# A change to a kernel

A Trainium2 kernel in Tile. Each change is traced through the code before it is run; then its result is given, and at the end why.

## The inputs

From the reference program:

~~~python
D_MODEL = 1024
BATCH = 1
SEQ = 256
DEPTH = 1
CHUNK = 64
Q_BLOCK = 128
MEM_LEN = 256
EPS = 1e-6
DA_HEADS = 4
DA_QK_DIM = D_MODEL // 16
DA_V_DIM = 2 * DA_QK_DIM
DA_QK_COLS = DA_HEADS * 2 * DA_QK_DIM
DA_WIDTH = DA_HEADS * DA_V_DIM
GLA_HEADS = 4
GLA_K_DIM = D_MODEL // 16
GLA_V_DIM = D_MODEL // 8
GLA_QK_COLS = GLA_HEADS * GLA_K_DIM
GLA_WIDTH = GLA_HEADS * GLA_V_DIM
GLA_GATE_RANK = 16
GLA_TAU = 16.0
MIX_WIDTH = DA_WIDTH + GLA_WIDTH
IN_WIDTH = 2 * DA_QK_COLS + DA_WIDTH + 2 * GLA_QK_COLS + 2 * GLA_WIDTH + GLA_GATE_RANK
CROSS_HEADS = 4
CROSS_DIM = D_MODEL // CROSS_HEADS
N_GROUPS = 4
EXPERTS_PER_GROUP = 8
N_EXPERTS = N_GROUPS * EXPERTS_PER_GROUP
TOP_K = 2
D_EXPERT = D_MODEL // 2
EXPERT_BLOCK = 128
HEAD_DIM = 64
MOBA_HEADS = 8
MOBA_BLOCK = 256
MOBA_TOPK = 3
MOBA_Q_CHUNK = 8
DSA_HEADS = 8
DSA_TOPK = 256
DSA_Q_CHUNK = 16
IDX_HEADS = 8
IDX_DIM = 64
X_HEADS = 4
X_HEAD_DIM = 128
ROPE_THETA = 10000.0
RMS_EPS = 1e-6
N_BRANCH = 3
NEG_INF = -jnp.inf
def setup_inputs(seed=0):
    out = dict(first_inputs(seed))
    for name, value in second_inputs(seed + 1).items():
        if name != "x":
            out[name + "_2"] = value
    return out
def setup_inputs(seed=0):
    import zlib
    import numpy as np
    out = dict(_drawn_inputs(seed))
    spreads = {}
    factors = {'da_q_norm': 3.73,
     'lambda_k2': 5.096,
     'da_out_norm': 2.812,
     'gla_gate_b': 3.104,
     'gla_out_norm': 3.799,
     'norm_cross': 8.0,
     'norm_mem': 8.0,
     'cross_q_norm': 8.0,
     'cross_k_norm': 6.621,
     'b_group': 8.0,
     'b_expert': 4.527,
     'g_in_2': 7.54,
     'b_merge_2': 8.0,
     'g_mem_2': 8.0,
     'g_final_2': 2.67}
    for name, (base, spread) in spreads.items():
        noise = np.random.default_rng([zlib.crc32(name.encode()), seed]).standard_normal(out[name].shape)
        drawn = base * np.exp(spread * noise) if base else spread * noise
        out[name] = __import__('jax').numpy.asarray(drawn.astype(out[name].dtype))
    for name, factor in factors.items():
        out[name] = (out[name] * factor).astype(out[name].dtype)
    return out
~~~

## The kernel

This version passes the check below. Parts that the changes do not touch are left out, as marked.

~~~python
from contextlib import ExitStack, nullcontext
import numpy as np
import concourse.bass as bass
import concourse.tile as tile
from concourse import mybir
from concourse._compat import with_exitstack
F32 = mybir.dt.float32
F32R = mybir.dt.float32r
BF = mybir.dt.bfloat16
I32 = mybir.dt.int32
U8 = mybir.dt.uint8
OP = mybir.AluOpType
AF = mybir.ActivationFunctionType
AX = mybir.AxisListType
P = 128
T = 256
D = 1024
PSUM = bass.MemoryType.PSUM
NEG = -1e30
LAM_INIT = 0.8 - 0.6
PRIO = 400
V_MIX, V_CROSS, V_MEM, V_FFN, V_IN2, V_MEM2, V_MERGE = 0, 8, 16, 24, 32, 40, 48
V_DAQ, V_DAK, V_DAO, V_GLAO, V_CQ, V_CK = 72, 73, 74, 75, 76, 78
NVEC = 80
C_ID, C_U, C_IOTA, C_ROW, C_ONE, C_COS, C_SIN, C_CAUS = 0, 128, 256, 320, 321, 449, 577, 705
NCST = 961
M_TRI, M_BLK, M_MSK, M_PAIR = 0, 384, 640, 896
NMX = 898
def shape_constants():
# ... lines 30 to 32 left out
    same = (i[:, None] // 64) == (i[None, :] // 64)
    L = (same & (i[:, None] <= i[None, :])).astype(np.float32)
# ... lines 35 to 58 left out
def tile_layers(ctx: ExitStack, tc: tile.TileContext, A, out, dbg=None, upto=99):
    nc = tc.nc
    V, S, PE, G, SP = nc.vector, nc.scalar, nc.tensor, nc.gpsimd, nc.sync
    R1, R2, R3, UT, K2A, K2B = 5, 6, 1, 8, 26, 31
    REUSE = dict(reuse_waits="tile")
    PAD_SMALL, PAD_MX, PAD_MOE = 96, 224, 96
    const = ctx.enter_context(tc.tile_pool(name="const", bufs=1))
    small = ctx.enter_context(tc.tile_pool(name="small", bufs=4))
    pads = ctx.enter_context(tc.tile_pool(name="pads", bufs=1))
    ring1 = ctx.enter_context(tc.tile_pool(name="ring1", bufs=1))
    utp = ctx.enter_context(tc.tile_pool(name="utp", bufs=1))
    wspf = ctx.enter_context(tc.tile_pool(name="wspf", bufs=1))
    pmm = ctx.enter_context(tc.tile_pool(name="pmm", bufs=4, space=PSUM))
    psm = ctx.enter_context(tc.tile_pool(name="psm", bufs=4, space=PSUM))
    st = {"ring2": None, "n": 0, "wls": [], "floor": 10 ** 9}
    ORDER = "222222uuuu11111uuu3u"
    def unit(dt=F32):
        if st["ring2"] is None:
            return ring1.tile([P, 2048], dt, tag="w1", name="w1", bufs=R1)
        r = ORDER[st["n"] % len(ORDER)]
        st["n"] += 1
        if r == "u":
            return ut((P, 2048), dt)
        if r == "1":
            return ring1.tile([P, 2048], dt, tag="w1", name="w1", bufs=R1)
        if r == "2":
            return st["ring2"].tile([P, 2048], dt, tag="w2", name="w2", bufs=R2)
        return st["ring3"].tile([P, 2048], dt, tag="w3", name="w3", bufs=R3)
    def pad(pool, nbytes):
        G.memset(pool.tile([P, nbytes // 4], F32, name="pad")[:, :1], 0.0)
    def mmp(shape=(P, 512)):
        return pmm.tile(list(shape), F32, tag="mm", name="mm")
    def smp(shape=(P, 512)):
        return psm.tile(list(shape), F32, tag="sm", name="sm")
    def tiny(n, dt=F32):
        return small.tile([P, n], dt, tag=f"t{n}", name=f"t{n}", bufs=8 if n < 32 else 3)
    def k2(shape=(P, 512), dt=F32):
        return st["k2"].tile(list(shape), dt, tag="k2", name="k2")
    def ut(shape=(P, 2048), dt=F32, name="ut"):
        return utp.tile(list(shape), dt, tag="ut", name=name, bufs=UT)
    class InOrder:
        def __init__(self, ps=None):
            self.last = None
            if ps is not None:
                V.memset(ps[(slice(None),) + (0,) * (len(ps.shape) - 2) + (slice(0, 1),)], 0.0)
        def __call__(self, *a, **k):
            with tc.issue_after(self.last.ins) if self.last else nullcontext():
                self.last = PE.matmul(*a, **k)
    def dump(name, ap):
        if dbg is not None and name in dbg:
            SP.dma_start(dbg[name], ap)
    def open_layer(n, k2n, wn):
        st["wsp"] = tc.alloc_tile_pool(name="wsp" + n, bufs=wn, **REUSE)
        st["k2"] = tc.alloc_tile_pool(name="k2" + n, bufs=k2n, **REUSE)
    def close_layer():
        for k in ("k2", "wsp"):
            st[k].release()
    def w_units(W, c0, n, k0, nd, dmas=1, before=None):
        us = []
        for k in range(k0, k0 + nd, 4):
            u = unit()
            v = u[:, :4 * n].rearrange("p (d n) -> p d n", d=4)
            c = 4 // dmas
            for i in range(0, 4, c):
                if before:
                    before(k + i, c)
                SP.dma_start(v[:, i:i + c], W[(k + i) * P:(k + i + c) * P, c0:c0 + n].rearrange("(d p) n -> p d n", p=P))
            us.append(v)
        return us
    pad(pads, PAD_SMALL)
    h = const.tile([P, 2, D], F32, name="h")
    cst = const.tile([P, NCST], F32, name="cst")
# ... lines 131 to 133 left out
    vec = const.tile([P, NVEC], F32, name="vec")
    S.dma_start(vec, A["vecT"])
    xT = ut((P, 8, T), name="xT")
    def load_T(t, src):
        return lambda d, n: SP.dma_start(t[:, d:d + n], src[:, d * T:(d + n) * T].rearrange("p (d t) -> p d t", d=n))
    us = w_units(A["w_in"], 0, 512, 0, 8, 2, load_T(xT, A["xT"]))
    mx = tc.alloc_tile_pool(name="mx", bufs=1, **REUSE)
    open_layer("a", K2A, 2)
    cstm = mx.tile([P, NMX + PAD_MX // 4], F32, name="cstm")[:, :NMX]
    wgr = mx.tile([P, 8, 32], F32, name="wgr")
    gw = mx.tile([P, 256], F32, name="gw")
    gb = mx.tile([P, 256], F32, name="gb")
    wrt = mx.tile([P, 320], F32, name="wrt")
    brt = const.tile([P, 40], F32, name="brt")
    lamv = mx.tile([P, 4, 64], F32, name="lamv")
# ... lines 149 to 153 left out
    U = cst[:, C_U:C_U + P]
    hb = const.tile([P, 26], F32, name="hb")
# ... lines 156 to 158 left out
    junk_a = const.tile([P, 512], BF, name="junk_a")
    def col(i):
        return vec[:, i:i + 1]
    def rsqrt(ss, mul, n, eps=1e-6):
        ss = ss if isinstance(ss, list) else [ss]
        x, y, q = (tiny(n * len(ss)) for _ in range(3))
        for i, v in enumerate(ss):
            xs = x[:, i * n:(i + 1) * n]
            if isinstance(eps, float):
                V.tensor_scalar(xs, v, mul, eps, op0=OP.mult, op1=OP.add)
            else:
                m = eps.shape[1]
                V.scalar_tensor_tensor(xs.rearrange("p (m k) -> p m k", m=m), v.rearrange("p (m k) -> p m k", m=m), mul,
                                       eps[:, :, None].to_broadcast([P, m, n // m]), op0=OP.mult, op1=OP.add)
        G.tensor_scalar(y.bitcast(I32), x.bitcast(I32), -0.5, float(0x5f3759df), op0=OP.mult, op1=OP.add)
        for _ in range(3):
# ... lines 175 to 179 left out
    def rsqrt2(x):
        y, q = tiny(2), tiny(2)
        V.tensor_scalar(y.bitcast(I32), x.bitcast(I32), -0.5, float(0x5f3759df), op0=OP.mult, op1=OP.add)
        for f in (3.0, 12.0, 768.0):
            for c in range(2):
                s = slice(c, c + 1)
                V.scalar_tensor_tensor(q[:, s], y[:, s], y[:, s], x[:, s], op0=OP.mult, op1=OP.mult)
            for c in range(2):
                s = slice(c, c + 1)
                V.scalar_tensor_tensor(y[:, s], q[:, s], f, y[:, s], op0=OP.subtract, op1=OP.mult)
        return y
    def row_ms(src):
        p = tiny(4)
        for b in range(2):
            S.activation(junk_a, src(0, b), AF.Square, scale=1 / 32, accum_out=p[:, 2 * b:2 * b + 1])
            V.scalar_tensor_tensor(junk_a, src(1, b), 1 / 1024, src(1, b), op0=OP.mult, op1=OP.mult,
                                   accum_out=p[:, 2 * b + 1:2 * b + 2])
        return p
    def row_stats(p):
        ss, ev = tiny(2), tiny(2)
        V.scalar_tensor_tensor(ss, p[:, 0:2], 1e-6, p[:, 2:4], op0=OP.add, op1=OP.add)
        G.tensor_scalar(ev, ss, 1e-6, None, op0=OP.mult)
        return rsqrt(ss, 1.0, 2, 0.0), ev
    def rows4(t=None):
        if t is not None:
            return lambda tt, b: t[:, tt, b * 512:(b + 1) * 512]
        ts = [[k2() for _ in range(2)] for _ in range(2)]
        return lambda tt, b: ts[tt][b]
    def load_rows(src):
        r = rows4()
        for tt in range(2):
            for b in range(2):
                SP.dma_start(r(tt, b), src[tt * P:(tt + 1) * P, b * 512:(b + 1) * 512])
        return r
    hss = {}
    def residual(ps, blk, c0=None, n=512):
        c0 = blk * 512 if c0 is None else c0
        for tt in range(2):
            hs = h[:, tt, c0:c0 + n]
            V.tensor_tensor(hs, ps[tt][:, :n], hs, op=OP.add)
        if blk == 0:
            hss["p"] = tiny(8)
        for tt in range(2):
            S.activation(junk_a[:, :n], h[:, tt, c0:c0 + n], AF.Square, scale=1 / 32,
                         accum_out=hss["p"][:, 2 * blk + tt:2 * blk + tt + 1])
        if blk == 2:
            V.tensor_tensor(hss["p"][:, 2:4], hss["p"][:, 2:4], hss["p"][:, 4:6], op=OP.add)
    def h_rs():
        ss = tiny(2)
        V.scalar_tensor_tensor(ss, hss["p"][:, 0:2], 1e-6, hss["p"][:, 2:4], op0=OP.add, op1=OP.add)
        return rsqrt2(ss)
    def scaled(xn, src, rs):
        for b in range(2):
            V.tensor_scalar(xn(0, b), src(0, b), rs[:, 0:1], None, op0=OP.mult)
            S.activation(xn(1, b), src(1, b), AF.Copy, scale=rs[:, 1:2])
        return xn
    def evac_split(hi, lo, ps, g=None):
        if g is None:
            S.activation(hi, ps, AF.Copy)
            V.tensor_tensor(lo, ps, hi.bitcast(F32), op=OP.subtract)
        else:
            st["ev"] = (S.activation(hi, ps, AF.Copy, scale=g),
                        V.scalar_tensor_tensor(lo, ps, g, hi.bitcast(F32), op0=OP.mult, op1=OP.subtract))
    def ut_pair():
        return ut((P, 8, T), F32R, "uh"), ut((P, 8, T), F32R, "ul")
    def feature_major(xn, v0, pair=None, qs=range(4)):
        uh, ul = pair or ut_pair()
        for q in qs:
            ps = smp((P, 2, T))
            for tt in range(2):
                for dd in range(2):
                    d = 2 * q + dd
                    PE.transpose(ps[:, dd, tt * P:(tt + 1) * P], xn(tt, d // 4)[:, d % 4 * P:(d % 4 + 1) * P], ident)
            for dd in range(2):
                d = 2 * q + dd
                evac_split(uh[:, d], ul[:, d], ps[:, dd], col(v0 + d))
        return uh, ul
    hsrc = rows4(h)
    def w_split(src, fill):
        d, n = src.shape[1:]
        if fill:
            wh = wspf.tile([P, d * n], F32R, tag="whf", name="whf", bufs=2)
            wl = wspf.tile([P, d * n], F32R, tag="wlf", name="wlf", bufs=2)
        else:
            wh = st["wsp"].tile([P, d * n], F32R, tag="whm", name="whm")
            wl = st["wsp"].tile([P, d * n], F32R, tag="wlm", name="wlm")
        wh = wh.rearrange("p (d n) -> p d n", d=d)
        wl = wl.rearrange("p (d n) -> p d n", d=d)
        with tc.high_priority(offset=0 if fill else max(0, min(PRIO, tc.cur_priority - st["floor"]))):
# ... lines 269 to 271 left out
        return wh, wl
    def gemm(uT, W, c0, n, form, fill=0, nd=8, ps=None, part=None, us=None, step=None, ends=None, first=None):
        uh, ul = uT
        lo, cnt = part or (0, nd)
        d0, d1 = ends or (0, nd - 1)
        nf = n // P if form == "B" else 0
        if ps is None:
            ps = [mmp((P, 2, T)) for _ in range(nf // 2)] if form == "B" else [mmp() for _ in range(2)]
        at = 0
        if us is None:
            us, at = w_units(W, c0, n, lo, cnt), lo
        step = 1 if fill else step or 2
        for k in range(0, cnt, step):
            if first:
                for dd in range(step):
                    first(lo + k + dd)
            wh, wl = w_split(us[(lo + k - at) // 4][:, (lo + k - at) % 4:(lo + k - at) % 4 + step], fill)
            ds_ = [lo + k + dd for dd in range(step)]
            if form == "A":
                for tt in range(2):
                    for dd, d in enumerate(ds_):
                        o, sl = ps[tt][:, :n], slice(tt * P, (tt + 1) * P)
                        PE.matmul(o, uh[:, d, sl], wh[:, dd], start=d == d0, stop=False)
                        PE.matmul(o, uh[:, d, sl], wl[:, dd], start=False, stop=False)
                        PE.matmul(o, ul[:, d, sl], wh[:, dd], start=False, stop=d == d1)
            else:
                for dd, d in enumerate(ds_):
                    for f in range(nf):
                        o, sl = ps[f // 2][:, f % 2], slice(f * P, (f + 1) * P)
                        PE.matmul(o, wh[:, dd, sl], uh[:, d], start=d == d0 and f % 2 == 0, stop=False,
                                  skip_group_check=True)
                        PE.matmul(o, wh[:, dd, sl], ul[:, d], start=False, stop=False, skip_group_check=True)
                        PE.matmul(o, wl[:, dd, sl], uh[:, d], start=False, stop=d == d1, skip_group_check=True)
        return ps
    class Filler:
        def __init__(self, uT, W, c0, form):
            self.a, self.form, self.ps, self.k = (uT, W, c0), form, None, 0
            self.us = w_units(W, c0, 512, 0, 8)
        def run(self, n=8):
            n = min(n, 8 - self.k)
            self.ps = gemm(*self.a, 512, self.form, fill=1, ps=self.ps, part=(self.k, n), us=self.us)
            self.k += n
    def gemm_res(uT, W, then=None, halves=(0, 1)):
        ps = [None, None]
        for half in halves:
            for blk in range(2):
                ps[blk] = gemm(uT, W, blk * 512, 512, "A", ps=ps[blk], part=(4 * half, 4),
                               ends=(4 * halves[0], 4 * halves[1] + 3))
        for blk in range(2):
            residual(ps[blk], blk)
            if then:
                then(blk)
    W_IN = A["w_in"]
    def split_T(pair, raw, v0):
        return lambda d: evac_split(pair[0][:, d], pair[1][:, d], raw[:, d], col(v0 + d))
# ... lines 327 to 330 left out
        for tt in range(2):
# ... lines 332 to 334 left out
    SP.dma_start(gb, bass.AP(tensor=A["gb"].tensor, offset=A["gb"].offset, ap=[[0, P], [1, 256]]))
# ... lines 336 to 340 left out
    msk = mx.tile([P, 256], U8, name="msk")
# ... lines 342 to 349 left out
    grT = mx.tile([P, T], F32, name="grT")
# ... lines 351 to 360 left out
    for tt in range(2):
# ... lines 362 to 364 left out
        for tt in range(2):
            V.scalar_tensor_tensor(z[:, tt], zps[:, tt], rs1[:, tt:tt + 1], gb, op0=OP.mult, op1=OP.add)
    V.scalar_tensor_tensor(az, z, -1.0, z, op0=OP.mult, op1=OP.max)
    S.activation(az, az, AF.Exp, scale=-1.0)
    S.activation(az, az, AF.Ln, bias=1.0)
# ... lines 370 to 372 left out
    SP.dma_start(lamv, bass.AP(tensor=A["lam"].tensor, offset=A["lam"].offset, ap=[[0, P], [64, 4], [1, 64]]))
# ... lines 374 to 380 left out
    for tt in range(2):
# ... lines 382 to 390 left out
    for tt in range(2):
# ... lines 392 to 401 left out
        for tt in range(2):
            V.tensor_tensor(kn_[tt], dkps[tt].rearrange("p (a b) -> p a b", a=8),
                            rk[:, 8 * tt:8 * tt + 8, None].to_broadcast([P, 8, 64]), op=OP.mult)
    Ub, ones_b = const.tile([P, P], BF, name="Ub"), const.tile([P, P], BF, name="ones_b")
# ... lines 406 to 408 left out
    SP.dma_start(brt, bass.AP(tensor=A["b_rt"].tensor, offset=A["b_rt"].offset, ap=[[0, P], [1, 40]]))
# ... lines 410 to 413 left out
    def mem_T():
        mT.extend(ut_pair())
        for d in range(8):
            split_T(mT, memt, V_MEM)(d)
        mst.extend(row_stats(row_ms(memx)))
# ... lines 419 to 422 left out
    def mem_gemm(i, n=8):
        if i not in mf:
            mf[i] = Filler(mT, A["w_ckv"], i * 512, "A")
        mf[i].run(n)
    def mem_keys(blk):
        ps = mf[blk].ps
        ss4 = tiny(4)
        mkn[blk] = kn_ = [k2((P, 2, 256)) for _ in range(2)]
        for tt in range(2):
            S.activation(kn_[tt].rearrange("p a b -> p (a b)"), ps[tt], AF.Copy)
        for tt in range(2):
            for hh in range(2):
                S.activation(junk_a[:, :256], kn_[tt][:, hh], AF.Square, accum_out=ss4[:, 2 * tt + hh:2 * tt + hh + 1])
        rk = rsqrt(ss4, 1.0 / 256, 4, mst[1])
        for tt in range(2):
            G.tensor_tensor(kn_[tt], kn_[tt], rk[:, 2 * tt:2 * tt + 2, None].to_broadcast([P, 2, 256]), op=OP.mult)
    def mem_keys_T(blk):
        kn_ = mkn[blk]
        for hh in range(2):
            pt = smp((P, 2, T))
            for tt in range(2):
                for cc in range(2):
                    PE.transpose(pt[:, cc, tt * P:(tt + 1) * P], kn_[tt][:, hh, cc * P:(cc + 1) * P],
                                 ident)
            for cc in range(2):
                S.activation(kT[2 * blk + hh][:, cc], pt[:, cc], AF.Copy, scale=col(V_CK + cc))
    def mem_values(blk):
        ps = mf[2 + blk].ps
        if blk == 0:
            vvs.append(ut((P, 4, 512), name="vv"))
        for tt in range(2):
            S.activation(vvs[0][:, 2 * tt + blk], ps[tt], AF.Copy, scale=mst[0][:, tt:tt + 1])
    dkT = []
    for tt in range(2):
        ps = smp((P, 4, P))
# ... lines 458 to 460 left out
        S.activation(x, ps, AF.Copy, scale=col(V_DAK))
        dkT.append(x)
    R1t = mx.tile([P, T], F32, name="R1t")
    ps = smp((P, 2, P))
    for tt in range(2):
# ... lines 466 to 469 left out
    lt = mx.tile([P, 64], F32, name="lt")
# ... lines 471 to 475 left out
    nlam = const.tile([P, 1], F32, name="nlam")
# ... lines 477 to 516 left out
    def diff_pT(tt):
        pT = []
        for kt in range(tt + 1):
            ps = smp((P, 4, P))
            for hd in range(4):
                PE.transpose(ps[:, hd], smt[tt][hd][0][:, kt * P:(kt + 1) * P], ident)
            p = k2((P, 4, P))
            S.activation(p, ps, AF.Copy)
            pT.append(p)
        pTd.append(pT)
# ... lines 527 to 537 left out
    for tt in range(2):
        S.activation(gv[tt], vps2[tt], AF.Copy, scale=rs1[:, tt:tt + 1])
    diff_scores(1)
    aT = [k2((P, 4, P)) for _ in range(2)]
    for tt in range(2):
# ... lines 543 to 555 left out
    for tt in range(2):
        ps = smp((P, 2, P))
# ... lines 558 to 563 left out
    for tt in range(2):
        S.activation(dv[tt], dps[tt], AF.Copy, scale=rs1[:, tt:tt + 1])
# ... lines 566 to 569 left out
        ps = smp((P, 2, P))
# ... lines 571 to 586 left out
    for tt in range(2):
# ... lines 588 to 617 left out
    for tt in range(2):
        ps = smp((P, 4, P))
# ... lines 620 to 627 left out
    for tt in range(2):
        t = k2()
        S.activation(t, gps2[tt], AF.Tanh, scale=hr1[:, tt:tt + 1])
        V.scalar_tensor_tensor(t, t, 1.0, gps2[tt], op0=OP.add, op1=OP.mult)
        gt.append(t)
    for tt in range(2):
# ... lines 634 to 640 left out
    for tt in range(2):
# ... lines 642 to 648 left out
    ch = cl = None
    def cat(b, src, g, tt):
        ps = smp((P, 4, P))
        for hd in range(4):
            PE.transpose(ps[:, hd], src[:, hd], ident)
        sl = (slice(None), slice(4 * b, 4 * b + 4), slice(tt * P, (tt + 1) * P))
        evac_split(ch[sl], cl[sl], ps, g)
    ch, cl = ut_pair()
    for tt in range(2):
        cat(1, og[tt], hb[:, 25:26], tt)
    for tt in range(2):
        cat(0, da[tt], hb[:, 24:25], tt)
    uc = []
    def uc_half(b):
        uc[:] = feature_major(hsrc, V_CROSS, uc or None, range(2 * b, 2 * b + 2))
# ... lines 664 to 672 left out
        ps = gemm(uc, A["w_cq"], blk * 512, 512, "B")
# ... lines 674 to 685 left out
        for tt in range(2):
# ... lines 687 to 696 left out
        for tt in range(2):
# ... lines 698 to 717 left out
    for hd in range(4):
        ps = smp((P, 2, T))
        for tt in range(2):
            for mt in range(2):
                PE.transpose(ps[:, mt, tt * P:(tt + 1) * P], pt_in[hd][tt][:, mt * P:(mt + 1) * P], ident)
        p = wspf.tile([P, 2, T], F32, tag="whf", name="p", bufs=2)
        S.activation(p, ps, AF.Copy)
        ps = smp((P, 2, T))
# ... lines 726 to 733 left out
    def by_chunk(t):
        return lambda tt, d: t[:, tt, d * P:(d + 1) * P]
    def rows_T(xfT, x, b):
        for q in range(2 * b, 2 * b + 2):
            ps = smp((P, 2, T))
            for tt in range(2):
                for dd in range(2):
                    d = 2 * q + dd
                    PE.transpose(ps[:, dd, tt * P:(tt + 1) * P], x(tt, d), ident)
            S.activation(xfT[:, 2 * q], ps[:, 0], AF.Copy, scale=col(V_FFN + 2 * q))
            V.tensor_scalar(xfT[:, 2 * q + 1], ps[:, 1], col(V_FFN + 2 * q + 1), None, op0=OP.mult)
    def logits(b):
        rows_T(xfT, by_chunk(h), b)
        if b == 0:
            lps.append(smp((P, 2, 40)))
        for d in range(4 * b, 4 * b + 4):
            for tt in range(2):
                st["busy"] = PE.matmul(lps[0][:, tt], xfT[:, d, tt * P:(tt + 1) * P], wrt[:, d * 40:(d + 1) * 40],
                                       start=d + tt == 0, stop=d == 7, skip_group_check=True)
    gemm_res((oh, ol), A["w_co"], logits)
    dump("h2", h)
    close_layer()
# ... lines 756 to 758 left out
    moeg = tc.alloc_tile_pool(name="moeg", bufs=1, **REUSE)
    moeb = tc.alloc_tile_pool(name="moeb", bufs=1, **REUSE)
    st["ring3"] = tc.alloc_tile_pool(name="ring3", bufs=1, **REUSE)
    st["ring2"] = tc.alloc_tile_pool(name="ring2", bufs=1, **REUSE)
    def mt(shape, name, dt=F32):
        return moeb.tile([P] + list(shape), dt, name=name)
    def bc(ap, n):
        return ap[:, :, None].to_broadcast([P, 2, n])
    xnt = moeg.tile([P, 2, D], F32, name="xn")
    rs = row_stats(hss["p"])[0]
    for b in range(2):
        for tt in range(2):
            S.activation(rows4(xnt)(tt, b), hsrc(tt, b), AF.Copy, scale=rs[:, tt:tt + 1])
    xn = by_chunk(xnt)
    idle = smp()
    for i in range(3):
        with tc.issue_after(st["busy"].ins):
            st["busy"] = PE.matmul(idle, ident, cst[:, :512], start=True, stop=True)
    lg = mt([2, 40], "lg")
    for tt in range(2):
# ... lines 779 to 784 left out
    for tt in range(2):
# ... lines 786 to 790 left out
    for tt in range(2):
        V.max(top[:, tt], mle[:, tt])
    V.tensor_copy(vale[:, :, :2], top[:, :, :2])
    for tt in range(2):
        V.match_replace(ml2[:, tt], vale[:, tt], mle[:, tt], 1e37)
    M = mt([2, 32], "M", BF)
    V.tensor_scalar(M, ml2, 1e36, None, op0=OP.is_gt)
    pps = smp((P, 2, 32))
    with tc.issue_after(st["busy"].ins):
        PE.matmul(pps[:, 0], Ub, M[:, 0], start=True, stop=True)
    PE.matmul(pps[:, 1], ones_b, M[:, 0], start=True, stop=False)
# ... lines 802 to 805 left out
    def gather(q, half):
        if half == 0:
            Dm = moeg.tile([P, 2, 4, 32], F32, tag="Dm", name="Dm", bufs=2)
# ... lines 809 to 811 left out
            sel[q] = (Dm, moeg.tile([P, 8, P], F32, tag="xg", name="xg", bufs=2))
        Dm, xg = sel[q]
        for d0 in (4 * half, 4 * half + 2):
# ... lines 815 to 819 left out
            V.tensor_scalar(xg[:, d0], ps[:, 0], col(V_FFN + d0), None, op0=OP.mult)
            S.activation(xg[:, d0 + 1], ps[:, 1], AF.Copy, scale=col(V_FFN + d0 + 1))
    gather(0, 0)
    eg, se, pg = mt([2, 4], "eg"), mt([2], "se"), mt([2], "pg")
    V.tensor_tensor(eg, lg[:, :, :4], vals[:, :, 0:1].to_broadcast([P, 2, 4]), op=OP.subtract)
    S.activation(eg, eg, AF.Exp)
    V.tensor_reduce(se, eg, axis=AX.X, op=OP.add)
    gate, den = mt([2, 32], "gate"), mt([2], "den")
    V.tensor_tensor(gate, mle, vale[:, :, 0:1].to_broadcast([P, 2, 32]), op=OP.subtract)
    S.activation(gate, gate, AF.Exp)
    V.tensor_tensor(gate, gate, M, op=OP.mult)
    V.tensor_reduce(den, gate, axis=AX.X, op=OP.add)
    V.tensor_tensor(den, den, se, op=OP.mult)
    V.reciprocal(pg, den)
    V.tensor_tensor(gate, gate, bc(pg, 32), op=OP.mult)
    V.tensor_scalar(over, pos, 32.5, None, op0=OP.is_gt)
    V.tensor_tensor(over, over, gate, op=OP.mult)
    cps = smp((P, 64))
    for tt in range(2):
        PE.matmul(cps[:32, 0:1], M[:, tt], ones_b[:, :1], start=tt == 0, stop=tt == 1)
    flag = moeb.tile([32, 1], F32, name="flag")
    V.tensor_scalar(flag, cps[:32, 0:1], 32.5, None, op0=OP.is_gt)
    cps = smp((P, 64))
    PE.matmul(cps[:32, 0:1], U[:32, :32], flag, start=True, stop=True)
    ohr = moeb.tile([32, 32], F32, name="ohr")
    V.tensor_scalar(ohr, iota[:32], cps[:32, 0:1], flag, op0=OP.is_equal, op1=OP.mult)
    cps = smp((P, 64))
    PE.matmul(cps[:1, :32], cst[:32, C_ROW:C_ROW + 1], ohr, start=True, stop=True)
    PE.matmul(cps[:1, 32:33], flag, ones[:32, :1], start=True, stop=True)
    lst = moeb.tile([1, 33], I32, name="lst")
    pad(moeb, PAD_MOE)
    V.tensor_copy(lst, cps[:1, :33])
    loads, loaded = [], []
    def chained():
        return tc.issue_after(st["dma"].ins) if 0 < len(loaded) < len(ORDER) else nullcontext()
    def add_gu(q, k):
        def go(g, j):
            u = unit().rearrange("p (d n) -> p d n", d=4)
            with chained():
                st["dma"] = SP.dma_start(u, A[g][4 * q + j, 4 * k * P:(4 * k + 4) * P, :].rearrange("(p d) n -> p d n", p=P))
            return [u]
        loads.extend([lambda g=g, j=j: go(g, j) for g in ("w_e_gate", "w_e_up") for j in range(4)])
    PARTS = ((0, 512), (512, 256), (768, 256))
    def add_dn(q, k, fine):
        def src(j):
            return A["w_e_down"][4 * q + j, 2 * k * P:2 * (k + 1) * P, :].rearrange("(p c) n -> p (c n)", p=P)
        def go(j):
            u = unit()
            with chained():
                st["dma"] = SP.dma_start(u, src(j))
            return [u]
        def go_fine():
            us = [unit() for _ in range(4)]
            for c0, n in PARTS:
                for j in range(4):
                    SP.dma_start(us[j][:, 2 * c0:2 * (c0 + n)], src(j)[:, 2 * c0:2 * (c0 + n)])
            return us
        loads.extend([go_fine] if fine else [lambda j=j: go(j) for j in range(4)])
    for q in range(8):
        for k in range(2):
            add_gu(q, k)
        for k in range(2):
            add_dn(q, k, fine=q == 7 and k == 1)
    def fetch(n):
        while len(loaded) < n:
            loaded.extend(loads.pop(0)())
    def weights(n):
        st["i"] += n
        fetch(st["i"])
        return loaded[st["i"] - n:st["i"]]
    st["i"] = 0
    fetch(len(ORDER))
    def silu_mul(o, gp, up, t):
        S.activation(t, gp, AF.Tanh, scale=0.5)
        V.scalar_tensor_tensor(t, t, 1.0, gp, op0=OP.add, op1=OP.mult)
        V.scalar_tensor_tensor(o, t, 0.5, up, op0=OP.mult, op1=OP.mult)
    def experts(q):
        Dm, xg = sel[q]
        gp, up = mmp(), mmp()
        for k in range(2):
            for g, ps in enumerate((gp, up)):
                us = weights(4)
                for dd in range(4):
                    d = 4 * k + dd
                    for j in range(4):
                        PE.matmul(ps[32 * j:32 * j + 32], xg[:, d, 32 * j:32 * j + 32], us[j][:, dd],
                                  start=d == 0, stop=d == 7, tile_position=(0, 32 * j))
                if q == 0 and k == g == 0:
# ... lines 908 to 910 left out
        t = wspf.tile([P, 512], F32, tag="whf", name="mt", bufs=2)
        silu_mul(t, gp, up, t)
        ps = smp((P, 4, P))
        for c in range(4):
            PE.transpose(ps[:, c], t[:, c * P:(c + 1) * P], ident)
        hT = moeg.tile([P, 4, P], F32, tag="hT", name="hT", bufs=1)
        S.activation(hT, ps, AF.Copy)
        V.tensor_tensor(Dm, Dm, gate[:, :, 4 * q:4 * q + 4, None].to_broadcast([P, 2, 4, 32]), op=OP.mult)
        ps = smp((P, 2, P))
        for tt in range(2):
            PE.transpose(ps[:, tt], Dm[:, tt].rearrange("p e s -> p (e s)"), ident)
        DT = moeg.tile([P, 2, P], F32, tag="DT", name="DT", bufs=1)
        V.tensor_copy(DT, ps)
        parts = PARTS if q == 7 else ((0, 512), (512, 512))
        dn = [mmp() for _ in parts]
        def down(us, k, cc, b):
            c = 2 * k + cc
            c0, n = parts[b]
            for j in range(4):
                w = us[j][:, 2 * c0:2 * (c0 + n)].rearrange("p (b c n) -> p c b n", c=2, n=256 if c0 else 512)[:, cc]
                PE.matmul(dn[b][32 * j:32 * j + 32, :n], hT[:, c, 32 * j:32 * j + 32], w, start=c == 0, stop=c == 3,
                          tile_position=(0, 32 * j))
        def rows(b):
            c0, n = parts[b]
            o = wspf.tile([P, 512], F32, tag="wlf", name="eo", bufs=2)
            S.activation(o[:, :n // 2], dn[b][:, :n // 2], AF.Copy)
            V.tensor_copy(o[:, n // 2:n], dn[b][:, n // 2:n])
            ps = []
            for tt in range(2):
                ps.append(smp())
                PE.matmul(ps[tt][:, :n], DT[:, tt], o[:, :n], start=True, stop=True)
            if q == 7:
                residual(ps, b, c0, n)
                u2r[:] = feature_major(hsrc, V_IN2, u2r or None, range(c0 // 256, (c0 + n) // 256))
            else:
                for tt in range(2):
                    hs = h[:, tt, c0:c0 + n]
                    V.tensor_tensor(hs, ps[tt], hs, op=OP.add)
        if q < 7:
            for k in range(2):
                us = weights(4)
                for cc in range(2):
                    for b in range(2):
                        down(us, k, cc, b)
            for b in range(2):
                rows(b)
        else:
            us = [weights(4), weights(4)]
            for b in range(3):
                for k in range(2):
                    for cc in range(2):
                        down(us[k], k, cc, b)
                rows(b)
    def overflow():
        xfT = ut((P, 8, T), name="xfo")
        ow = moeg.tile([P, 2, 512], F32, tag="xg", name="ow", bufs=2)
        hd_ = [wspf.tile([P, 2, T], F32, tag="wlf", name="eo", bufs=2) for _ in range(2)]
        for t in [xfT, ow] + hd_:
            G.memset(t[:, 0, :1], 0.0)
        n_over = nc.values_load(lst[0:1, 32:33], min_val=0, max_val=15)
        with tc.If(n_over > 0, preferred_fallthrough_block=False):
            with tc.For_i(0, n_over, 1) as i:
                e = nc.values_load(lst[0:1, bass.ds(i, 1)], min_val=0, max_val=31)
                for b in range(2):
                    rows_T(xfT, xn, b)
                gc = mt([2], "gc")
                V.tensor_copy(gc, over[:, :, bass.ds(e, 1)].rearrange("p a b -> p (a b)"))
                pss = [[mmp((P, 2, T)) for _ in range(2)] for _ in range(2)]
                for g, W in enumerate((A["w_e_gate"], A["w_e_up"])):
                    for k in range(4):
                        G.dma_start(ow, W[bass.ds(e, 1), (k // 2) * 512:(k // 2) * 512 + 512, :]
                                     .rearrange("o (p d) n -> p (o d) n", p=P)[:, k % 2 * 2:k % 2 * 2 + 2])
                        for dd in range(2):
                            d = 2 * k + dd
                            for c in range(4):
                                PE.matmul(pss[g][c // 2][:, c % 2], ow[:, dd, c * P:(c + 1) * P], xfT[:, d],
                                          start=d == 0 and c % 2 == 0, stop=d == 7, skip_group_check=True)
                for f in range(2):
                    silu_mul(hd_[f], pss[0][f], pss[1][f], hd_[f])
                dn = [[mmp() for _ in range(2)] for _ in range(2)]
                for c in range(4):
                    w = A["w_e_down"][bass.ds(e, 1), c // 2 * T:(c // 2 + 1) * T, :].rearrange("o (p c) n -> p (o c n)", c=2)
                    G.dma_start(ow[:, 0], w[:, c % 2 * 512:c % 2 * 512 + 512])
                    G.dma_start(ow[:, 1].rearrange("p (b n) -> p b n", b=2),
                                w[:, 1024:].rearrange("p (b c n) -> p b c n", b=2, c=2)[:, :, c % 2])
                    for tt in range(2):
                        for b in range(2):
                            PE.matmul(dn[tt][b], hd_[c // 2][:, c % 2, tt * P:(tt + 1) * P], ow[:, b], start=c == 0, stop=c == 3)
                for tt in range(2):
                    for b in range(2):
                        hs = h[:, tt, b * 512:(b + 1) * 512]
                        V.scalar_tensor_tensor(hs, dn[tt][b], gc[:, tt:tt + 1], hs, op0=OP.mult, op1=OP.add)
    m2 = {}
    def mem2_in():
        t = ut((P, 2, D))
        for tt in range(2):
            SP.dma_start(t[:, tt], A["mem_2"][tt * P:(tt + 1) * P])
        m2["x"] = rows4(t)
    def mem2_T():
        m2["T"] = feature_major(scaled(m2["x"], m2["x"], row_stats(row_ms(m2["x"]))[0]), V_MEM2)
    xkv = []
    def mem2_k():
        xkv.append(ut((P, 4, 512), name="xkv"))
        ps = gemm(m2["T"], A["w_mem_kv_2"], 0, 512, "B", fill=1)
        for f in range(2):
            S.activation(xkv[0][:, f], ps[f].rearrange("p a b -> p (a b)"), AF.Copy)
    def mem2_v():
        ps = gemm(m2["T"], A["w_mem_kv_2"], 512, 512, "A", fill=1)
        for tt in range(2):
            S.activation(xkv[0][:, 2 + tt], ps[tt], AF.Copy)
    u2r = []
    for q in range(8):
        experts(q)
        if 1 < q < 6:
            (mem2_in, mem2_T, mem2_k, mem2_v)[q - 2]()
        if q == 0:
            fetch(st["i"] + 12)
            overflow()
    dump("h3", h)
    xkT = [xkv[0][:, f].rearrange("p (a b) -> p a b", a=2) for f in range(2)]
    xv = [xkv[0][:, 2 + tt] for tt in range(2)]
    st["ring2"].release()
    st["ring3"].release()
    st["ring2"] = None
    moeb.release()
    moeg.release()
    if upto <= 3:
        return
    open_layer("b", K2B, 2)
    W2 = A["w_in_2"]
    rs2 = h_rs()
    V.tensor_scalar(rs2, rs2, -1.0 / 8192, None, op0=OP.mult)
    u2 = feature_major(scaled(rows4(), hsrc, rs2), V_IN2)
    trig = k2((P, 2, 2, 64))
    for tt in range(2):
        V.tensor_scalar(trig[:, 0, tt], cst[:, C_COS + 64 * tt:C_COS + 64 * tt + 64], rs2[:, tt:tt + 1], None, op0=OP.mult)
        V.tensor_scalar(trig[:, 1, tt], cst[:, C_SIN + 64 * tt:C_SIN + 64 * tt + 64], rs2[:, tt:tt + 1], None, op0=OP.mult)
    def rope(o, ps, tt, late=False):
        n = ps.shape[1]
        cos = trig[:, 0, tt] if late else cst[:, C_COS + 64 * tt:C_COS + 64 * tt + 64]
        sin = trig[:, 1, tt] if late else cst[:, C_SIN + 64 * tt:C_SIN + 64 * tt + 64]
        cos, sin = (t[:, None, :].to_broadcast([P, n, 64]) for t in (cos, sin))
        a, b = k2((P, n, 64)), k2((P, n, 64))
        V.tensor_tensor(a, ps, cos, op=OP.mult)
        V.tensor_tensor(b, ps, sin, op=OP.mult)
        V.tensor_tensor(o[:, :, :32], a[:, :, :32], b[:, :, 32:], op=OP.add)
        V.tensor_tensor(o[:, :, 32:], a[:, :, 32:], b[:, :, :32], op=OP.add)
    def heads(ps):
        return ps.rearrange("p (a b) -> p a b", b=64)
    def roped_T(c0):
        ps = gemm(u2, W2, c0, 512, "A")
        r = []
        for tt in range(2):
            o = k2((P, 8, 64))
            rope(o, heads(ps[tt]), tt)
            r.append(pairs_T(o))
        return r
    def pairs_T(o):
        pt = smp((P, 4, P))
        for p in range(4):
            PE.transpose(pt[:, p], o[:, 2 * p:2 * p + 2].rearrange("p a b -> p (a b)"), ident)
        x = k2((P, 4, P))
        S.activation(x, pt, AF.Copy)
        return x
    ps0 = gemm(u2r, W2, 4096, 320, "A")
    ps1 = gemm(u2r, W2, 4416, 264, "A")
    iqT, wq = [], []
    ikT = k2((P, T))
    for tt in range(2):
# ... lines 1080 to 1085 left out
        V.tensor_scalar(w, ps1[tt][:, 256:264], rs2[:, tt:tt + 1], float(8.0 ** -1.5), op0=OP.mult, op1=OP.mult)
        wq.append(w)
        iqT.append(pairs_T(o))
        pt = smp((P, P))
        PE.transpose(pt, ik2.rearrange("p a b -> p (a b)"), ident)
# ... lines 1091 to 1093 left out
    for tt in range(2):
        nk = (tt + 1) * P
        acc = accs[tt]
        for p0 in range(0, 4, 4 // (tt + 1)):
# ... lines 1098 to 1104 left out
            for r in range(2):
                rl = k2((P, n, nk))
                S.activation(rl, pss[r], AF.Relu)
                for p in range(n):
                    g = 2 * (p0 + p) + r
                    if p0 + p + r == 0:
                        V.tensor_scalar(acc, rl[:, p], wq[tt][:, g:g + 1], 0.0, op0=OP.mult, op1=OP.add)
                    else:
                        V.scalar_tensor_tensor(acc, rl[:, p], wq[tt][:, g:g + 1], acc, op0=OP.mult, op1=OP.add)
        V.tensor_tensor(acc, acc, cst[:, C_CAUS + 256 - nk:C_CAUS + 256], op=OP.add)
    def top64(tt, n):
        for _ in range(n):
            t8 = tiny(8)
            V.max(t8, accs[tt])
            V.match_replace(accs[tt], t8, accs[tt], -3e38)
    def top_mask(tt):
        nk = (tt + 1) * P
        V.tensor_scalar(dmask[tt], accs[tt], -2e38, NEG, op0=OP.is_ge, op1=OP.mult)
        V.tensor_tensor(dmask[tt], dmask[tt], cst[:, C_CAUS + 256 - nk:C_CAUS + 256], op=OP.min)
    def gate_T(c0):
        ps = gemm(u2, W2, c0, 512, "B")
        r = []
        for f in range(2):
            t = k2((P, 2, T))
            S.activation(t, ps[f], AF.Tanh, scale=0.5)
            V.scalar_tensor_tensor(t, t, 1.0, ps[f], op0=OP.add, op1=OP.mult)
            r.append(t)
        return r
    def split4(ps2, sg):
        yh = [k2((P, 2, T), F32R) for _ in range(2)]
        yl = [k2((P, 2, T), F32R) for _ in range(2)]
        for f in range(2):
            y = k2((P, 2, T))
            V.scalar_tensor_tensor(y, ps2[f], 0.5, sg[f], op0=OP.mult, op1=OP.mult)
            S.activation(yh[f], y, AF.Copy)
            V.tensor_tensor(yl[f], y, yh[f].bitcast(F32), op=OP.subtract)
        return yh, yl
    class Chunks:
        def __init__(self, ts):
            self.ts = ts
        def __getitem__(self, ix):
            p, d = ix[0], ix[1]
            return self.ts[d // 2][(p, d % 2) + tuple(ix[2:])]
    def attend(qT, kT, v, masks):
        pT = [[None] * 2 for _ in range(2)]
        for tt in range(2):
# ... lines 1151 to 1196 left out
    def plain(c0):
        ps = gemm(u2, W2, c0, 512, "A")
        r = []
        for tt in range(2):
            x = k2()
            S.activation(x, ps[tt], AF.Copy)
            r.append(x)
        return r
# ... lines 1205 to 1214 left out
        up = gemm((Chunks(y[0]), Chunks(y[1])), W, blk * 512, 512, "B", nd=4)
# ... lines 1216 to 1235 left out
    for tt in range(2):
# ... lines 1237 to 1240 left out
    xqT = [k2((P, 2, T)) for _ in range(2)]
    ps = gemm(u2, W2, 4680, 512, "B")
    for f in range(2):
        S.activation(xqT[f], ps[f], AF.Copy)
    xgt = gate_T(5192)
    e = [[None] * 2 for _ in range(4)]
    isc = float(128.0 ** -0.5)
    for tt in range(2):
# ... lines 1249 to 1266 left out
    for hd in range(4):
        ps = smp((P, 2, T))
        for tt in range(2):
            for m in range(2):
                PE.transpose(ps[:, m, tt * P:(tt + 1) * P], e[hd][tt][:, m * P:(m + 1) * P], ident)
        p = k2((P, 2, T))
        S.activation(p, ps, AF.Copy)
        if hd % 2 == 0:
            ys.append(smp((P, 2, T)))
        for m in range(2):
            PE.matmul(ys[hd // 2][:, hd % 2], xv[m][:, hd * P:(hd + 1) * P], p[:, m], start=m == 0, stop=m == 1)
# ... lines 1278 to 1280 left out
    for blk in range(2):
        branch(0, ym, A["w_up_moba_2"], blk, True)
        branch(1, yd, A["w_up_dsa_2"], blk, False)
        branch(2, yx, A["w_up_cross_2"], blk, False)
    uu = ut_pair()
    for q in range(4):
        sl = slice(2 * q, 2 * q + 2)
        S.activation(uu[0][:, sl], uacc[:, sl], AF.Copy, scale=0.5)
        V.scalar_tensor_tensor(uu[1][:, sl], uacc[:, sl], 0.5, uu[0][:, sl].bitcast(F32), op0=OP.mult, op1=OP.subtract)
    gemm_res(uu, A["w_out_2"])
    dump("h4", h)
    gfin = ut((P, 2, D), name="gfin")[:, 0]
    S.dma_start(gfin, bass.AP(tensor=A["g_final"].tensor, offset=A["g_final"].offset, ap=[[0, P], [1, D]]))
    hg = [k2() for _ in range(2)]
    for tt in range(2):
# ... lines 1296 to 1298 left out
    for tt in range(2):
        S.activation(hg[tt], hg[tt], AF.Copy, scale=rs[:, tt:tt + 1])
        SP.dma_start(out[tt * P:(tt + 1) * P, :512], hg[tt])
        o = k2()
        V.scalar_tensor_tensor(o, h[:, tt, 512:], rs[:, tt:tt + 1], gfin[:, 512:], op0=OP.mult, op1=OP.mult)
        SP.dma_start(out[tt * P:(tt + 1) * P, 512:], o)
    close_layer()
def pack(inputs):
    f = {k: np.asarray(v) for k, v in inputs.items()}
    c, m = shape_constants()
    row = lambda *n: [f[k].reshape(-1) for k in n]
    vecs = np.concatenate(row("norm_mix", "norm_cross", "norm_mem", "norm_ffn", "g_in_2", "g_mem_2", "b_merge_2",
                              "da_q_norm", "da_q_norm", "da_k_norm", "da_k_norm", "da_out_norm", "gla_out_norm",
                              "cross_q_norm", "cross_k_norm")).reshape(NVEC, P)
    woven = lambda w, c: w.reshape(32, -1, c, P, w.shape[-1]).transpose(0, 1, 3, 2, 4).reshape(w.shape)
    chunks = lambda w: np.ascontiguousarray(w.reshape(8, P, -1).transpose(1, 0, 2).reshape(P, -1))
    feature = lambda x: x.T.reshape(8, P, T).transpose(1, 0, 2).reshape(P, -1)
    a = {
        "x": f["x"][0], "mem": f["mem"][0], "mem_2": f["mem_2"][0],
        "xT": feature(f["x"][0]), "memT": feature(f["mem"][0]), "vecT": vecs.T, "cst": c, "cstm": m,
        "lam": np.concatenate([f[k] for k in ("lambda_q1", "lambda_k1", "lambda_q2", "lambda_k2")], 0),
        "gw": np.tile(np.pad(f["gla_gate_w"][0], ((0, 16), (0, 0))), (4, 1)), "gb": f["gla_gate_b"],
        "w_gr": chunks(np.pad(f["w_in"][0][:, 3072:3088], ((0, 0), (0, 16)))),
        "w_rt": chunks(np.concatenate([f["w_group"][0], np.zeros((D, 4), np.float32), f["w_expert"][0]], 1)),
        "b_rt": np.concatenate([f["b_group"][0], np.full(4, -3e38, np.float32), f["b_expert"][0]])[None],
        "g_final": f["g_final_2"][None],
    }
    for k in ("w_in", "w_o", "w_cq", "w_ckv", "w_co", "w_e_gate", "w_e_up", "w_e_down", "w_in_2", "w_mem_kv_2",
              "w_up_moba_2", "w_up_dsa_2", "w_up_cross_2", "w_out_2"):
        a[k] = f[k][0]
    for k in ("w_e_gate", "w_e_up"):
        a[k] = woven(a[k], 4)
    w = a["w_e_down"].reshape(32, 2, 2, P, D).transpose(0, 1, 3, 2, 4)
    a["w_e_down"] = np.concatenate([w[..., i:j].reshape(32, 2, P, -1) for i, j in ((0, 512), (512, 768), (768, D))],
                                   -1).reshape(32, 512, D)
    return {k: np.ascontiguousarray(v) for k, v in a.items()}
_INS = ("x", "mem", "mem_2", "xT", "memT", "vecT", "cst", "cstm", "lam", "gw", "gb", "w_gr", "w_rt", "b_rt", "g_final",
        "w_in", "w_o", "w_cq", "w_ckv", "w_co", "w_e_gate", "w_e_up", "w_e_down", "w_in_2", "w_mem_kv_2",
        "w_up_moba_2", "w_up_dsa_2", "w_up_cross_2", "w_out_2")
def kernel(**inputs):
    import concourse.bacc as bacc
    from concourse.bass_utils import run_bass_kernel_spmd
    arrays = pack(inputs)
    nc = bacc.Bacc("TRN2", target_bir_lowering=False, num_devices=1)
    A = {k: nc.dram_tensor(k, arrays[k].shape, mybir.dt.from_np(arrays[k].dtype), kind="ExternalInput").ap()
         for k in _INS}
    out = nc.dram_tensor("out", (T, D), F32, kind="ExternalOutput").ap()
    with tile.TileContext(nc) as tc:
        tile_layers(tc, A, out)
    r = run_bass_kernel_spmd(nc, [{k: arrays[k] for k in _INS}], core_ids=[0])
    return r.results[0]["out"].reshape(1, T, D)
~~~

## The check

Each version is built for the chip and then run in the instruction-level simulator with its race detector on. The run must end, and the outputs must be finite and agree with the reference within bounds. A version can fail by a data race, a semaphore race, a deadlock, NaN or inf, wrong values, a read of memory that it has not written, or a refusal by the build. The simulator fills memory that was never written with NaN and refuses most reads of bytes that still belong to an earlier tile. Tile gives a tile its slot at its first write; tiles of one tag take their slots in the order in which the code first writes them, while other ready work may be reordered; a deadlock over slots is found when the kernel is built.

## Change 1, to the kernel above

~~~diff
--- before.py
+++ after.py
@@ -81,9 +81,13 @@
             return ut((P, 2048), dt)
         if r == "1":
             return ring1.tile([P, 2048], dt, tag="w1", name="w1", bufs=R1)
-        if r == "2":
-            return st["ring2"].tile([P, 2048], dt, tag="w2", name="w2", bufs=R2)
         return st["ring3"].tile([P, 2048], dt, tag="w3", name="w3", bufs=R3)
+    def unit_pair():
+        if ORDER[st["n"] % len(ORDER)] + ORDER[(st["n"] + 1) % len(ORDER)] == "22":
+            st["n"] += 2
+            t = st["ring2"].tile([P, 4096], F32, tag="w2", name="w2", bufs=R2 // 2)
+            return t, [t[:, :2048], t[:, 2048:]]
+        return None, [unit(), unit()]
     def pad(pool, nbytes):
         G.memset(pool.tile([P, nbytes // 4], F32, name="pad")[:, :1], 0.0)
     def mmp(shape=(P, 512)):
@@ -852,29 +856,26 @@
     loads, loaded = [], []
     def chained():
         return tc.issue_after(st["dma"].ins) if 0 < len(loaded) < len(ORDER) else nullcontext()
+    def go(src):
+        t, us = unit_pair()
+        for u, w in [(t, src)] if t is not None else zip(us, (src[:, :2048], src[:, 2048:])):
+            with chained():
+                st["dma"] = SP.dma_start(u, w)
+        return us
     def add_gu(q, k):
-        def go(g, j):
-            u = unit().rearrange("p (d n) -> p d n", d=4)
-            with chained():
-                st["dma"] = SP.dma_start(u, A[g][4 * q + j, 4 * k * P:(4 * k + 4) * P, :].rearrange("(p d) n -> p d n", p=P))
-            return [u]
-        loads.extend([lambda g=g, j=j: go(g, j) for g in ("w_e_gate", "w_e_up") for j in range(4)])
+        loads.extend([lambda g=g, j=j: [u.rearrange("p (d n) -> p d n", d=4) for u in go(A[g][2 * q + j, k])]
+                      for g in ("w_gate_2", "w_up_2") for j in range(2)])
     PARTS = ((0, 512), (512, 256), (768, 256))
     def add_dn(q, k, fine):
         def src(j):
             return A["w_e_down"][4 * q + j, 2 * k * P:2 * (k + 1) * P, :].rearrange("(p c) n -> p (c n)", p=P)
-        def go(j):
-            u = unit()
-            with chained():
-                st["dma"] = SP.dma_start(u, src(j))
-            return [u]
         def go_fine():
-            us = [unit() for _ in range(4)]
+            us = [u for _ in range(2) for u in unit_pair()[1]]
             for c0, n in PARTS:
                 for j in range(4):
                     SP.dma_start(us[j][:, 2 * c0:2 * (c0 + n)], src(j)[:, 2 * c0:2 * (c0 + n)])
             return us
-        loads.extend([go_fine] if fine else [lambda j=j: go(j) for j in range(4)])
+        loads.extend([go_fine] if fine else [lambda j=j: go(A["w_down_2"][2 * q + j, k]) for j in range(2)])
     for q in range(8):
         for k in range(2):
             add_gu(q, k)
@@ -1009,20 +1010,28 @@
     def mem2_T():
         m2["T"] = feature_major(scaled(m2["x"], m2["x"], row_stats(row_ms(m2["x"]))[0]), V_MEM2)
     xkv = []
-    def mem2_k():
-        xkv.append(ut((P, 4, 512), name="xkv"))
-        ps = gemm(m2["T"], A["w_mem_kv_2"], 0, 512, "B", fill=1)
-        for f in range(2):
-            S.activation(xkv[0][:, f], ps[f].rearrange("p a b -> p (a b)"), AF.Copy)
-    def mem2_v():
-        ps = gemm(m2["T"], A["w_mem_kv_2"], 512, 512, "A", fill=1)
-        for tt in range(2):
-            S.activation(xkv[0][:, 2 + tt], ps[tt], AF.Copy)
+    def mem2_kv(i):
+        if i == 0:
+            xkv.append(ut((P, 4, 512), name="xkv"))
+        u = ut()
+        SP.dma_start(u, A["w_mem_kv_2"][i])
+        us = u.rearrange("p (d n) -> p d n", d=8)
+        if i < 2:
+            ps = gemm(m2["T"], None, 0, 256, "B", fill=1, us=[us[:, :4], us[:, 4:]])
+            S.activation(xkv[0][:, i], ps[0].rearrange("p a b -> p (a b)"), AF.Copy)
+        else:
+            ps = gemm(m2["T"], None, 0, 256, "A", fill=1, us=[us[:, :4], us[:, 4:]])
+            for tt in range(2):
+                S.activation(xkv[0][:, 2 + tt, (i - 2) * 256:(i - 1) * 256], ps[tt][:, :256], AF.Copy)
     u2r = []
     for q in range(8):
         experts(q)
-        if 1 < q < 6:
-            (mem2_in, mem2_T, mem2_k, mem2_v)[q - 2]()
+        if q == 1:
+            mem2_in()
+        if q == 2:
+            mem2_T()
+        if 2 < q < 7:
+            mem2_kv(q - 3)
         if q == 0:
             fetch(st["i"] + 12)
             overflow()
@@ -1326,15 +1335,18 @@
     for k in ("w_in", "w_o", "w_cq", "w_ckv", "w_co", "w_e_gate", "w_e_up", "w_e_down", "w_in_2", "w_mem_kv_2",
               "w_up_moba_2", "w_up_dsa_2", "w_up_cross_2", "w_out_2"):
         a[k] = f[k][0]
+    a["w_mem_kv_2"] = a["w_mem_kv_2"].reshape(8, P, 4, 256).transpose(2, 1, 0, 3).reshape(4, P, 2048)
     for k in ("w_e_gate", "w_e_up"):
         a[k] = woven(a[k], 4)
     w = a["w_e_down"].reshape(32, 2, 2, P, D).transpose(0, 1, 3, 2, 4)
     a["w_e_down"] = np.concatenate([w[..., i:j].reshape(32, 2, P, -1) for i, j in ((0, 512), (512, 768), (768, D))],
                                    -1).reshape(32, 512, D)
+    for k in ("gate", "up", "down"):
+        a[f"w_{k}_2"] = a["w_e_" + k].reshape(16, 2, 2, P, 2048).transpose(0, 2, 3, 1, 4).reshape(16, 2, P, 4096)
     return {k: np.ascontiguousarray(v) for k, v in a.items()}
 _INS = ("x", "mem", "mem_2", "xT", "memT", "vecT", "cst", "cstm", "lam", "gw", "gb", "w_gr", "w_rt", "b_rt", "g_final",
-        "w_in", "w_o", "w_cq", "w_ckv", "w_co", "w_e_gate", "w_e_up", "w_e_down", "w_in_2", "w_mem_kv_2",
-        "w_up_moba_2", "w_up_dsa_2", "w_up_cross_2", "w_out_2")
+        "w_in", "w_o", "w_cq", "w_ckv", "w_co", "w_e_gate", "w_e_up", "w_e_down", "w_gate_2", "w_up_2", "w_down_2", "w_in_2",
+        "w_mem_kv_2", "w_up_moba_2", "w_up_dsa_2", "w_up_cross_2", "w_out_2")
 def kernel(**inputs):
     import concourse.bacc as bacc
     from concourse.bass_utils import run_bass_kernel_spmd
~~~

### Trace

1. The diff in order.
- `unit()` loses its `"2"` branch.
- `unit_pair()` is new: tag `w2` becomes `[P, 4096]` with `bufs=R2 // 2` = 3.
- `go(src)` is shared by gate, up and down loads. It issues one 16 KiB-per-partition DMA for a ring2 pair, or two of 8 KiB.
- `add_gu` and `add_dn` read `w_gate_2`, `w_up_2` and `w_down_2`. `go_fine` takes its tiles from `unit_pair`.
- `mem2_k`/`mem2_v` become `mem2_kv(i)`, four parts of 256 columns, each loading one `ut` tile (tags `ut`, `mm`, `whf`, `wlf`).
- The loop runs `mem2_in` at q=1, `mem2_T` at q=2 and `mem2_kv` at q=3..6.
- `pack` reshapes `w_mem_kv_2` and adds three arrays. `_INS` lists them.

2. Can `unit()` now meet `"2"` and fall into ring3 wrongly? `ORDER` is 6+4+5+3+1+1 = 20 letters: indices 0-5 `2`, 6-9 `u`, 10-14 `1`, 15-17 `u`, 18 `3`, 19 `u`. Each `go` advances `n` by 2. `go_fine` calls `unit_pair` twice, so it advances `n` by 4. `mem2_kv` calls `ut()` directly and passes `us`, so `w_units` is skipped. `overflow` also uses `ut`. Before ring2 exists, `unit()` returns ahead of any increment. Hence `n` stays even, and indices 0, 2 and 4 always give `"22"`. Pairs (14,15) = `1u` and (18,19) = `3u` go through `unit()` correctly. Closed by `st["n"] += 2` and the even start.

3. Space of ring2: 6 x 8192 = 49152 bytes before, 3 x 16384 = 49152 after. The `ut` tag keeps 8 slots of 8192. The smaller `whf` tiles share a tag whose maximum is still 512 elements or more. No growth.

4. Fetch counts. `fetch(20)` makes ten pops of 2, exactly 20. `weights(4)` in experts(0) consumes 24, so `loaded` = 24. `fetch(st["i"] + 12)` gives 36. q=1 ends at i = loaded = 48, with nothing fetched ahead after that. All slices of `loaded` are four whole units in j order. In `chained()`, `len(loaded)` is 0 for the first pair, so `st["dma"]` is not read before it is set. That first go is a ring2 pair with a single DMA. For split pairs, the second DMA follows the first on the same SP queue. The last chained unit is before 20. No missing key.

5. Does any `w2` slot wait on itself? Units 0,1 / 2,3 / 4,5 hold the three slots. Units 20,21 take the slot of 0,1, which both get read in the first `weights(4)`. The next, 22,23, take that of 2,3, read by the same group. Units 24,25 of the advance fetch take that of 4,5, read in the second group of q=0. Every reader precedes the new write in the code. Closed.

6. Does tag `ut` exceed 8 live tiles, now that the memory loads always draw on it?
- First fetch: indices 6-9, 15-17 and 19 are 8 tiles, as many as the slots, all read in q=0 before the next `u` unit.
- Before overflow, units 24..35 are indices 4..15: `22uuuu11111u`, so 5 `u`. With `xfo` that is 6.
- q=2: x is held, plus at most 4 units per `weights(4)`: 5. `mem2_T` has x plus two: 3.
- q=3, `mem2_kv(0)`: the pair T, `u` and `xkv`: 4. `xkv` is first written by the activation after `u` is loaded, so the order of first writes is u, then xkv, with room for both.
- q=4..6: T (2), `xkv` (1) and at most 4 units: 7.
- q=7 down: total units 8 x 24 = 192, so the last eight are 184..191, indices 4..11: `22uuuu11`. Four `u` stay live through all three `b`. `xkv` makes 5, and `u2r` from `rows(0)` makes 7. T is dead after q=6.

Maximum 7 of 8 after q=0. As first writes in each tag follow the code, the earliest unfinished instruction can always get its slot. Ring1 at q=7 down holds 2 of 5. No deadlock here.

7. Are the gate/up bytes the same? `woven` yields, per expert, [k=2][P][4][512], i.e. two blocks of P x 2048. `reshape(16, 2, 2, P, 2048)` is [pair, expert, k, p, 2048], and 16*2*2*128*2048 = 16777216 = 32*1024*512. `transpose(0, 2, 3, 1, 4)` gives [pair, k, p, expert, 2048]. `A[g][2 * q + j, k]` is then [P, 4096], with expert 4q+2j in the first half and 4q+2j+1 in the second. The two j of gate give units 0..3, and then up the same. The rearrange `"p (d n) -> p d n"` gives 4 x 512, matching the old `(p d) n` view. q=7, j=1: index 15, experts 30 and 31, the last row. Equal.

8. Down: `w_e_down` per expert and k is P x 2048 in the 512/256/256 order, and the same transpose keeps each 2048 run whole. `w_down_2[2q+j, k]` halves equal the old `src(j)`. `go_fine` still reads `w_e_down`, which stays in `_INS`, as does what overflow reads. At units 188..191 it holds `uu` and `11`, so its 12 partial DMAs cover 0..1024, 1024..1536 and 1536..2048 of each tile before `down` for each part. Nothing is unwritten.

9. Late binding: the lambdas fix `g` and `j`, while `q` and `k` are arguments of `add_gu`/`add_dn`, one scope per call. `go` now takes an AP, and `t is not None` picks the full source. Dims 128 and 128 with contiguous rows of 16 KiB: far below the 65,535 descriptors per engine in the Trainium skill's DMA page.

10. A pair is one tile read through two slices. May its slot be reused after only one half is read? The release depends on all accessors of the tile, so the next DMA waits for matmuls on both halves. Tile puts in the DMA completion waits. No race.

11. `mem2_kv` layout: (1024,1024) to `reshape(8, P, 4, 256)` = [d, p, i, n], transposed to [i, p, d, n], then (4, P, 2048). `us = u.rearrange(..., d=8)` gives n=256, and rows d*128+p match `feature_major`'s chunk d.
- i=0,1, form B: nf = 2, one `mmp((P, 2, T))`. `ps[0][:, f % 2]` takes features 256i+128f, and the copy to `xkv[0][:, i]` is 512 wide, as the old `ps[f]`.
- PSUM bits: only d=0, f=0 starts. The clear covers the whole bank, and f=1's first matmul overwrites where the bits are clear, the disjoint-column idiom of the Trainium skill's PSUM page. Three matmuls per (d, f) follow without start.
- i=2,3, form A: `ps[tt][:, :256]`, start at d=0, copied to `xkv[0][:, 2 + tt, 0:256]` and then `256:512`. Together 512 columns, written before xv reads them in layer b.

12. In `gemm`, W = None is untouched since `us` is given; k=0..7 with step 1 gives `us[k // 4][:, k % 4:k % 4 + 1]`: k=0 first half chunk 0, k=4 second half chunk 0, k=7 chunk 3. `w_split` sees d=1, n=256. Its inner lines are left out; the printed tiles take [P, d*n]. `mm` needs 1 or 2 of 4 slots, and experts' accumulators are done with in code order.

13. `m2["x"]` is written at q=1 by SP and read at q=2, and the T pair at q=3..6. No name is read before it is made: `xkv[0]` is appended at i=0, and `mem2_kv` ends at q=6, ahead of `xkT`. Old `mem2_k` and `mem2_v` have no other printed caller.

14. No fault stands. The riskiest new access is the paired ring2 tile filled by one DMA and read as two experts' weights; the `transpose(0, 2, 3, 1, 4)` line together with the even `n` closes it. The `ut` count at q=7 peaks at 7 of 8. The forecast is that the version builds, runs to the end and agrees with the reference. What remains uncertain is the unprinted part of `w_split` and the experts.

Verdict before the run: it passes the check (chance of passing: 91 in 100).

### Result

The version passed the check. It also gave the right result on a Trainium2 chip.

## Why change 1 passed

A near version deadlocked:

~~~text
DeadlockException: Deadlock detected!
Tile Dm_4163 (needed by I-4164, InstTensorTensor from kernel.py::814) is waiting for a slot of tag 'Dm' (without tag= or offset=, a tile's tag is its name) of pool 'moeg' (bufs=2); all of that tag's slots are held by Dm_3578, Dm_3868.
Tile w3_3829 (needed by I-3831, InstDMACopy from kernel.py::863) is waiting for a slot of tag 'w3' (without tag= or offset=, a tile's tag is its name) of pool 'ring3' (bufs=1); all of that tag's slots are held by w3_3825.
[cut]
~~~

From that version to this one:

~~~diff
--- before.py
+++ after.py
@@ -1014,5 +1014,5 @@
         if i == 0:
             xkv.append(ut((P, 4, 512), name="xkv"))
-        u = unit()
+        u = ut()
         SP.dma_start(u, A["w_mem_kv_2"][i])
         us = u.rearrange("p (d n) -> p d n", d=8)
~~~

The new code breaks most easily at the parity of `st["n"]`. `unit_pair` takes ring2 only when two consecutive letters of `ORDER` are `"22"`, and `unit()` has lost its `"2"` branch, so a lone `2` falls through to `st["ring3"]`, whose tag `w3` has one slot. All other advances after the pools open are 2 or 4, so with `u = ut()` `n` stays even and no `2` is split.

The near version had `u = unit()` in `mem2_kv`. `experts` takes 24 units per q, so `n` is 96 after q=3 and 97 after `mem2_kv(0)`. The first group of q=4 then covers indices 17, 18, 19, 0, that is `u3` and `u2`. Both the `3` and the lone `2` ask for `w3`. The matmuls visit j=0..3 inside each `dd`, so the earlier tile is not released until `dd` = 3, while j=3 at `dd` = 0 already needs the later one.

That fits the message: `w3_3829` waits for the only slot, held by `w3_3825`. It names the tiles but not q=4, so the exact group is likely. The `Dm` wait is likely downstream, as experts stop advancing. The rule is slot counting, from the code and the message. Tile found the cycle while building, so that version gave no program for a chip.

The trace in hindsight. The forecast was right. Step 2 decided it: it asked whether a lone `"2"` can fall into ring3 and closed it with the even `n` and with `mem2_kv` calling `ut()` directly, the one line that differs in the near version. Step 6 covers the other cost of that line, the `ut` slots: recounted, 8 in the first fetch and at most 7 later hold.

Step 11 is false in "Three matmuls per (d, f) follow without start": at d=0, f=0 the first of the three has start, so only two follow there. The clearing argument is unaffected.

Steps 12 and 14 left `w_split` and `experts` open because of left-out lines; the pass in the simulator and the right result on the chip settle those doubts for this version.

To carry over. When an allocator pairs consecutive entries of a fixed ring order and its single-entry path no longer handles one ring, check that every caller advances the shared counter by an even amount, and trace where a split pair would land. Then count the slots of the tag that any diverted caller uses instead.
